# A change to a kernel

A Trainium2 kernel in Tile for eight cores. Each change is traced through the code before it is run; then its result is given, and at the end why.

## The inputs

From the reference program:

~~~python
D_MODEL = 1024
BATCH = 1
SEQ = 512
DEPTH = 1
N_META = 16
CHUNK = 64
EPS = 1e-6
M_HEADS = 4
M_DV = D_MODEL // M_HEADS
M_DQK = M_DV // 2
M_QK = M_HEADS * M_DQK
M_V = M_HEADS * M_DV
CONV_W = 4
F_BIAS = 3.0
G_HEADS = 4
G_DV = D_MODEL // G_HEADS
G_DK = G_DV // 2
G_QK = G_HEADS * G_DK
G_V = G_HEADS * G_DV
G_RANK = 16
G_TAU = 16.0
D_FF = ((8 * D_MODEL + 3 * 256 - 1) // (3 * 256)) * 256
PROJ_WIDTHS = (M_QK, M_QK, M_V, M_HEADS, M_HEADS, M_V, G_QK, G_QK, G_V, G_RANK, G_V, D_MODEL, D_MODEL)
N_PROJ = sum(PROJ_WIDTHS)
kernel_name = 'hybrid_mlstm_gla_block'
_drawn_inputs = setup_float32
def setup_float32(seed: int = 0) -> dict:
    key = jax.random.key(0)
    ks = jax.random.split(key, 24)
    f32 = jnp.float32
    nrm = lambda k, shape, s: jax.random.normal(k, shape, f32) * s
    m_gate_b = jnp.stack([nrm(ks[6], (DEPTH, M_HEADS), 0.01),
                          F_BIAS + nrm(ks[7], (DEPTH, M_HEADS), 0.1)], axis=1)
    return {
        'x': nrm(ks[0], (BATCH, SEQ, D_MODEL), 1.0),
        'meta_tokens': nrm(ks[1], (N_META, D_MODEL), 1.0),
        'norm1_g': 1.0 + nrm(ks[2], (DEPTH, D_MODEL), 0.02),
        'w_in': nrm(ks[3], (DEPTH, D_MODEL, N_PROJ), D_MODEL ** -0.5),
        'conv_w': nrm(ks[4], (DEPTH, CONV_W, 2 * M_QK), CONV_W ** -0.5),
        'conv_b': nrm(ks[5], (DEPTH, 2 * M_QK), 0.01),
        'm_gate_b': m_gate_b,
        'g_a2': nrm(ks[8], (DEPTH, G_RANK, G_QK), G_RANK ** -0.5),
        'g_a2_b': nrm(ks[9], (DEPTH, G_QK), 0.01),
        'm_head_g': 1.0 + nrm(ks[10], (DEPTH, M_HEADS, M_DV), 0.02),
        'g_head_g': 1.0 + nrm(ks[11], (DEPTH, G_HEADS, G_DV), 0.02),
        'w_branch_m': nrm(ks[12], (DEPTH, M_V, D_MODEL), M_V ** -0.5),
        'w_branch_g': nrm(ks[13], (DEPTH, G_V, D_MODEL), G_V ** -0.5),
        'w_out': nrm(ks[14], (DEPTH, D_MODEL, D_MODEL), D_MODEL ** -0.5),
        'norm2_g': 1.0 + nrm(ks[15], (DEPTH, D_MODEL), 0.02),
        'w_ff_gate': nrm(ks[16], (DEPTH, D_MODEL, D_FF), D_MODEL ** -0.5),
        'w_ff_up': nrm(ks[17], (DEPTH, D_MODEL, D_FF), D_MODEL ** -0.5),
        'w_ff_down': nrm(ks[18], (DEPTH, D_FF, D_MODEL), D_FF ** -0.5),
        'final_g': 1.0 + nrm(ks[19], (D_MODEL,), 0.02),
    }
def setup_float32(seed=0):
    import zlib
    import numpy as np
    out = dict(_drawn_inputs(seed))
    spreads = {}
    factors = {'norm1_g': 3.193,
     'conv_b': 64.0,
     'g_a2_b': 39.11,
     'm_head_g': 64.0,
     'g_head_g': 40.166,
     'norm2_g': 11.451,
     'final_g': 22.794}
    for name, (base, spread) in spreads.items():
        noise = np.random.default_rng([zlib.crc32(name.encode()), seed]).standard_normal(out[name].shape)
        drawn = base * np.exp(spread * noise) if base else spread * noise
        out[name] = __import__('jax').numpy.asarray(drawn.astype(out[name].dtype))
    for name, factor in factors.items():
        out[name] = (out[name] * factor).astype(out[name].dtype)
    return out
def setup_inputs():
    return {k: jnp.asarray(v).astype(jnp.bfloat16) for k, v in setup_float32(0).items()}
~~~

## The kernel

This version passes the check below. Lines that stand in the diff are not repeated here, as marked.

~~~python
import math
import numpy as np
import concourse.bass as bass
from concourse import mybir
from concourse.masks import make_identity
AF = mybir.ActivationFunctionType
OP = mybir.AluOpType
BF = mybir.dt.bfloat16
F32 = mybir.dt.float32
G8 = [list(range(8))]
ALL = ("core_a", "core_b", "hbm")
HEAD = ("core_b", "hbm")
NM = 16
T = NM + 512
EPS = 1e-6
DBR = 3080
def input_shard_spec():
    return {
        "g_a2": (None, None, HEAD),
        "g_a2_b": (None, HEAD),
        "m_gate_b": (None, None, HEAD),
        "m_head_g": (None, HEAD, None),
        "g_head_g": (None, HEAD, None),
        "w_branch_m": (None, None, ALL),
        "w_branch_g": (None, None, ALL),
        "w_out": (None, None, ALL),
        "norm2_g": (None, ALL),
        "w_ff_gate": (None, None, ALL),
        "w_ff_up": (None, None, ALL),
        "w_ff_down": (None, ALL, None),
        "final_g": (ALL,),
    }
def kernel(tc, ins, outs):
    nc = tc.nc
    out = outs[0]
    with (
        tc.sbuf_pool(name="cst", bufs=1) as cst,
        tc.sbuf_pool(name="wrk", bufs=2) as wrk,
        tc.psum_pool(name="psA", bufs=4) as psA,
        tc.psum_pool(name="psB", bufs=4) as psB,
    ):
        _body(tc, nc, ins, out, cst, wrk, psA, psB)
def _body(tc, nc, ins, out, cst, wrk, psA, psB):
    mm = nc.tensor.matmul
    V, A, P, S = nc.vector, nc.scalar, nc.gpsimd, nc.sync
    def st(shape, dt, name):
        return cst.tile(shape, dt, name=name)
    def pa(shape=(128, 512), dt=F32, nm="pa"):
        return psA.tile(list(shape), dt, name=nm, tag="pa")
# ... lines 50 to 206 stand in the diff
    Mx = st([128, T], F32, "Mx")
    wrow = st([1, T], F32, "wrow")
    acol = st([128, 5], F32, "acol")
    emc = st([128, 4], F32, "emc")
    qs = st([128, 3 + T], BF, "qs")
    ks = st([128, 3 + T], BF, "ks")
    P.memset(qs[:, 0:3], 0.0)
    P.memset(ks[:, 0:3], 0.0)
    qa = st([128, T], BF, "qa")
    ka = st([128, T], BF, "ka")
    vs = st([128, 4, 256], BF, "vs")
    vm = st([NM, 256], BF, "vm")
    zq = st([128, 4], F32, "zq")
    zk = st([128, 4], F32, "zk")
    Qd = st([128, 512], BF, "Qd")
    Kd = [st([128, NM + 128 * (c + 1)], BF, f"Kd{c}") for c in range(4)]
    E = st([128, 4, 512], BF, "E")
    Em = st([NM, 512], BF, "Em")
    at = st([128, 4, 512], BF, "at")
    atm = st([NM, 512], BF, "atm")
    zrow = st([1, 128], BF, "zrow")
    P.memset(zrow[:], 0.0)
    gate = st([128, 2, 512], BF, "gate")
    yT = [st([128, 2, 256], BF, f"yT{h}") for h in range(2)]
    yall = [st([128, 8, 512], BF, f"yall{h}") for h in range(2)]
    sg = [st([128, 512], BF, f"sg{b}") for b in range(2)]
    mg = [st([128, 256], BF, f"mg{h}") for h in range(2)]
    mall = [st([128, 8, 256], BF, f"mall{h}") for h in range(2)]
    xTo = st([128, 512], BF, "xTo")
    hT = [st([128, 256], F32, f"hT{h}") for h in range(2)]
    pay = [st([128, 260], BF, f"pay{h}") for h in range(2)]
    hall = [st([128, 8, 260], BF, f"hall{h}") for h in range(2)]
    ff = [st([128, 3, 256], BF, f"ff{h}") for h in range(2)]
    part = [st([128, 8, 256], BF, f"part{h}") for h in range(2)]
    recv = [st([128, 8, 256], BF, f"recv{h}") for h in range(2)]
# ... lines 242 to 278 stand in the diff
            a0 = max(j0, 128 * s)
            A.activation(out=E[:, s, a0 : j0 + 256], in_=Mx[:, NM + a0 : NM + j0 + 256], func=AF.Exp, scale=-1.0, bias=acol[:, s : s + 1])
        A.activation(out=Em[:, j0 : j0 + 256], in_=Mx[0:NM, NM + j0 : NM + j0 + 256], func=AF.Exp, scale=-1.0, bias=acol[0:NM, 4:5])
        for c in (2 * hf, 2 * hf + 1):
            P.affine_select(out=E[:, c, 128 * c : 128 * c + 128], in_=E[:, c, 128 * c : 128 * c + 128], pattern=[[1, 128]],
                            compare_op=OP.is_ge, fill=0.0, base=0, channel_multiplier=-1)
    def qk(hf):
# ... lines 286 to 292 stand in the diff
            mm(cp[:, 0:n], cbrm[:, i, :], oneb[0:1, 0:n], start=False, stop=True)
            th = wrk.tile([128, 272], F32, name="th")
            A.activation(out=th[:, 0:n], in_=cp[:, 0:n], func=AF.Tanh, scale=tsc[:], bias=tb[:])
            V.scalar_tensor_tensor(out=dst[:, c0 : c0 + n], in0=th[:, 0:n], scalar=1.0, in1=cp[:, 0:n], op0=OP.add, op1=OP.mult)
    def vproj(tiles):
        for i in tiles:
            n, c0 = (NM, 0) if i == 4 else (128, NM + 128 * i)
            p = pa()
# ... lines 301 to 317 stand in the diff
            j0 = 128 * c
            ex = wrk.tile([128, 128], BF, name="ex")
            A.activation(out=ex[:], in_=nB[:, NM + j0 : NM + j0 + 128], func=AF.Exp, scale=ig16[:, 1:2], bias=zq[:, c : c + 1])
            V.tensor_tensor(out=Qd[:, j0 : j0 + 128], in0=qa[:, NM + j0 : NM + j0 + 128], in1=ex[:], op=OP.mult)
            L = NM + 128 * (c + 1)
            ek = wrk.tile([128, T], BF, name="ek")
            A.activation(out=ek[:, 0:L], in_=nB[:, 0:L], func=AF.Exp, scale=ig16[:, 0:1], bias=zk[:, c : c + 1])
            V.tensor_tensor(out=Kd[c][:], in0=ka[:, 0:L], in1=ek[:, 0:L], op=OP.mult)
            ap_ = pb()
            for s in range(c):
                mm(ap_[:, 128 * s : 128 * s + 128], Kd[c][:, NM + 128 * s : NM + 128 * s + 128], Qd[:, j0 : j0 + 128], start=True, stop=True)
            o = 128 * c
            ks0 = NM + 128 * c
            mm(ap_[:, o : o + 128], zrow[:], zrow[:], start=True, stop=False, skip_group_check=True)
            mm(ap_[0:64, o : o + 128], Kd[c][:, ks0 : ks0 + 64], Qd[:, j0 : j0 + 128], start=False, stop=False, skip_group_check=True)
            mm(ap_[64:128, o + 64 : o + 128], Kd[c][:, ks0 + 64 : ks0 + 128], Qd[:, j0 + 64 : j0 + 128], start=False, stop=True, skip_group_check=True)
            V.tensor_tensor(out=at[:, 0 : c + 1, j0 : j0 + 128], in0=ap_[:, 0 : 128 * (c + 1)].rearrange("p (s j) -> p s j", j=128),
                            in1=E[:, 0 : c + 1, j0 : j0 + 128], op=OP.mult)
            am = pb((128, 128), F32, "am")
            mm(am[0:NM, :], Kd[c][:, 0:NM], Qd[:, j0 : j0 + 128], start=True, stop=True)
            V.tensor_tensor(out=atm[:, j0 : j0 + 128], in0=am[0:NM, :], in1=Em[:, j0 : j0 + 128], op=OP.mult)
    def num(hf):
        j0 = 256 * hf
# ... lines 341 to 351 stand in the diff
        sp_ = pb((128, 8), F32, "sums")
        for j in range(2):
            jj = j0 + 128 * j
            mm(sp_[:, j : j + 1], atm[:, jj : jj + 128], onem[0:NM, :], start=True, stop=False)
            for s in range(2 * hf + j + 1):
                mm(sp_[:, j : j + 1], at[:, s, jj : jj + 128], onem[:], start=False, stop=(s == 2 * hf + j))
            for d in range(2):
                mm(sp_[:, 2 + j : 3 + j], sq[:, d, 128 * j : 128 * j + 128], oneb[:, 0:1], start=(d == 0), stop=(d == 1))
        D = wrk.tile([128, 2], F32, name="D")
        A.activation(out=D[:], in_=sp_[:, 0:2], func=AF.Abs)
        V.tensor_tensor(out=D[:], in0=D[:], in1=emc[:, 2 * hf : 2 * hf + 2], op=OP.max)
        iD = wrk.tile([128, 2], F32, name="iD")
        V.reciprocal(out=iD[:], in_=D[:])
        u = wrk.tile([128, 2], F32, name="uu")
        V.tensor_tensor(out=u[:], in0=sp_[:, 2:4], in1=iD[:], op=OP.mult)
        V.tensor_tensor(out=u[:], in0=u[:], in1=iD[:], op=OP.mult)
        V.tensor_scalar(out=u[:], in0=u[:], scalar1=1.0 / 256.0, scalar2=EPS, op0=OP.mult, op1=OP.add)
        rs = wrk.tile([128, 2], F32, name="rs")
        P.tensor_tensor(out=rs[:], in0=u[:], in1=mhalf[:, 0:2], op=OP.pow)
        V.tensor_tensor(out=rs[:], in0=rs[:], in1=iD[:], op=OP.mult)
        sb = bcast(rs)
        gs = wrk.tile([128, 2, 256], F32, name="gs")
        for d in range(2):
            V.tensor_tensor(out=gs[:, d, :], in0=sb[:, 0:256], in1=gate[:, d, j0 : j0 + 256], op=OP.mult)
        V.tensor_tensor(out=yT[hf][:], in0=np_[:].rearrange("p (d j) -> p d j", d=2), in1=gs[:], op=OP.mult)
    def bcast(col):
        d = wrk.tile([128, 2, 128], F32, name="dgb")
        for j in range(2):
            V.tensor_scalar(out=d[:, j, :], in0=idf[:], scalar1=col[:, j : j + 1], scalar2=None, op0=OP.mult)
        p = pb()
        mm(p[:, 0:256], onesf[:], d[:].rearrange("p a b -> p (a b)"), start=True, stop=True)
        return p
    def mgates(hf):
# ... lines 385 to 401 stand in the diff
        for b, w in enumerate((wbm, wbg)):
# ... lines 403 to 409 stand in the diff
        m2 = wrk.tile([128, 256], F32, name="m2", tag="f1", bufs=10)
        V.scalar_tensor_tensor(out=m2[:], in0=sg[1][:, j0 : j0 + 256], scalar=1.0, in1=ps[1][:, 0:256], op0=OP.add, op1=OP.mult)
        V.tensor_tensor(out=mg[hf][:], in0=m1[:], in1=m2[:], op=OP.add)
    def xown():
        tp = pa((128, 512), BF, "tpo")
        for i in range(4):
            nc.tensor.transpose(tp[:, 128 * i : 128 * i + 128], xo[:, i, :], idb[:])
        A.copy(out=xTo[:], in_=tp[:])
    def wout_h(hf):
        j0 = 256 * hf
        p = pa()
# ... lines 421 to 427 stand in the diff
        A.activation(out=sq[:], in_=src[:], func=AF.Square)
        sp_ = pb((128, 8), F32, "sums2")
        for j in range(2):
            mm(sp_[:, j : j + 1], sq[:, 128 * j : 128 * j + 128], oneb[:, 0:1], start=True, stop=True)
        V.tensor_copy(payload[:, 256:260].bitcast(F32), sp_[:, 0:2])
    def rnorm(allt, name):
        s_ = wrk.tile([128, 2], F32, name=name + "s")
        V.tensor_reduce(out=s_[:], in_=allt[:, :, 256:260].bitcast(F32).rearrange("p r t -> p t r"), op=OP.add, axis=mybir.AxisListType.X)
        V.tensor_scalar(out=s_[:], in0=s_[:], scalar1=1.0 / 1024.0, scalar2=EPS, op0=OP.mult, op1=OP.add)
        r = wrk.tile([128, 2], F32, name=name + "r")
        P.tensor_tensor(out=r[:], in0=s_[:], in1=mhalf[:, 0:2], op=OP.pow)
        return r
    def ffn(hf):
        r2 = rnorm(hall[hf], "r2")
        pbc = bcast(r2)
        V.tensor_copy(r2b[hf][:], pbc[:, 0:256])
        for m in range(3):
            mw = 128 if m < 2 else 96
            pg = pa()
            for k in range(8):
                mm(pg[0:mw, 0:256], wg[:, k, 128 * m : 128 * m + mw], hall[hf][:, k, 0:256], start=(k == 0), stop=(k == 7))
            pu = pa()
            for k in range(8):
                mm(pu[0:mw, 0:256], wu[:, k, 128 * m : 128 * m + mw], hall[hf][:, k, 0:256], start=(k == 0), stop=(k == 7))
            z = wrk.tile([128, 256], F32, name="zf", tag="f1", bufs=10)
            V.tensor_tensor(out=z[0:mw], in0=pg[0:mw, 0:256], in1=r2b[hf][0:mw, :], op=OP.mult)
            t = wrk.tile([128, 256], F32, name="tf", tag="f1", bufs=10)
            A.activation(out=t[0:mw], in_=z[0:mw], func=AF.Tanh, scale=0.5)
            w_ = wrk.tile([128, 256], F32, name="wf", tag="f1", bufs=10)
            V.scalar_tensor_tensor(out=w_[0:mw], in0=t[0:mw], scalar=1.0, in1=z[0:mw], op0=OP.add, op1=OP.mult)
            V.tensor_tensor(out=ff[hf][0:mw, m, :], in0=w_[0:mw], in1=pu[0:mw, 0:256], op=OP.mult)
    def down(hf):
        for c2 in range(4):
            p = pa()
            for e in range(2):
                c = 2 * c2 + e
                for k in range(3):
                    kw = 128 if k < 2 else 96
                    mm(p[:, 256 * e : 256 * e + 256], wd[0:kw, k, 128 * c : 128 * c + 128], ff[hf][0:kw, k, :], start=(k == 0), stop=(k == 2))
            dst = part[hf][:, 2 * c2 : 2 * c2 + 2, :]
            src = p[:].rearrange("p (a j) -> p a j", a=2)
            if c2 % 2 == 0:
                A.copy(out=dst, in_=src)
            else:
                V.tensor_copy(dst, src)
    def final_sum(hf):
        p = pa()
        for r in range(8):
            mm(p[:, 0:256], idb[:], recv[hf][:, r, :], start=(r == 0), stop=(r == 7))
        t = wrk.tile([128, 256], F32, name="fs", tag="f1", bufs=10)
        V.scalar_tensor_tensor(out=t[:], in0=p[:, 0:256], scalar=0.5, in1=r2b[hf][:], op0=OP.mult, op1=OP.mult)
        h2 = wrk.tile([128, 256], F32, name="h2", tag="f1", bufs=10)
# ... lines 480 to 486 stand in the diff
        V.tensor_copy(pay2[hf][:, 0:256], tp[:])
    def emit(hf):
        rf = rnorm(oall[hf], "rf")
        for j in range(2):
            o = wrk.tile([128, 8, 128], BF, name="ot")
            src = oall[hf][:, :, 128 * j : 128 * j + 128]
            if j == 0:
                V.tensor_scalar(out=o[:], in0=src, scalar1=rf[:, j : j + 1], scalar2=None, op0=OP.mult)
            else:
# ... lines 496 to 529 stand in the diff
        ag(hall[0], pay[0], 3)
        branch(1)
        ag(mall[1], mg[1], 4)
        ffn(0)
# ... lines 534 to 548 stand in the diff
~~~

## The check

Each version is built for the chip and then run in the instruction-level simulator with its race detector on. The run must end, and the outputs must be finite and agree with the reference within bounds. A version can fail by a data race, a semaphore race, a deadlock, NaN or inf, wrong values, a read of memory that it has not written, or a refusal by the build. The simulator fills memory that was never written with NaN and refuses most reads of bytes that still belong to an earlier tile. Tile gives a tile its slot at its first write; tiles of one tag take their slots in the order in which the code first writes them, while other ready work may be reordered; a deadlock over slots is found when the kernel is built.

## Change 1, to the kernel above

~~~diff
--- before.py
+++ after.py
@@ -50,157 +50,170 @@
     def pb(shape=(128, 512), dt=F32, nm="pb"):
         return psB.tile(list(shape), dt, name=nm, tag="pb")
     x, w_in = ins["x"], ins["w_in"]
+    A.preload_act_table_set("softplus_and_others")
+    dum = st([128, 512], BF, "dum")
+    V.memset(dum[:], 1.0)
     xm = st([NM, 1024], BF, "xm")
     xt = [st([128, 1024], BF, f"xt{i}") for i in range(4)]
-    A.dma_start(out=xt[0][:], in_=x[0, 0:128, :])
-    A.dma_start(out=xm[:], in_=ins["meta_tokens"][:, :])
-    A.dma_start(out=xt[1][:], in_=x[0, 128:256, :])
-    A.dma_start(out=xt[2][:], in_=x[0, 256:384, :])
-    A.dma_start(out=xt[3][:], in_=x[0, 384:512, :])
+    S.dma_start(out=xt[0][:], in_=x[0, 0:128, :])
+    S.dma_start(out=xt[1][:], in_=x[0, 128:256, :])
     pid = S.partition_id()
     isg = pid // 4
     hh = pid % 4
     base = S.snap(isg * DBR + hh * 128)
     base2 = S.snap(isg * DBR + hh * 256)
     ooff = S.snap(isg * 3088 + hh * 256 + 2056)
-    h128 = S.snap(hh * 128)
+    soff = S.snap(isg * DBR + 2048)
     p128 = S.snap(pid * 128)
-    tab = np.zeros((8, 128, 2), np.float32)
-    tab[:4, :, 0] = 1.0
-    tab[4:, :, 1] = 1.0
-    sel = np.zeros((8, 40, 256), np.float32)
+    pidp = P.partition_id()
+    h128 = P.snap((pidp % 4) * 128)
+    import ml_dtypes
+    tab = np.zeros((8, 128, 258), np.float32)
+    tab[:4, :, 256] = 1.0
+    tab[4:, :, 257] = 1.0
     for c in range(4):
-        sel[c, 36 + c, 0:128] = 1.0
-        sel[c, 32 + c, 128:256] = 1.0
-    import ml_dtypes
-    tab_d = nc.inline_tensor(tab, name="tabf")
-    sel_d = nc.inline_tensor(sel.astype(ml_dtypes.bfloat16), name="tabs")
-    def wload(eng, name, ncols, src, segs=None):
+        tab[c, 4 + c, 0:128] = 1.0
+        tab[c, c, 128:256] = 1.0
+    tab_d = nc.inline_tensor(tab.astype(ml_dtypes.bfloat16), name="tabs")
+    def wload(eng, name, ncols, src):
         t = st([128, 8, ncols], BF, name)
         eng.dma_start(out=t[:], in_=src.rearrange("(k p) n -> p k n", p=128))
         return t
-    g1 = st([128, 8], BF, "g1")
+    def wload2(eng, name, src):
+        t = st([128, 4, 2, 128], BF, name)
+        eng.dma_start(out=t[:], in_=src.rearrange("(r p d) n -> p r d n", p=128, d=2))
+        return t
+    prm = st([18, 128], BF, "prm")
+    tb_ = st([128, 258], BF, "tb_")
+    ga2 = st([16, 128], BF, "ga2")
+    brow = st([33, 132], BF, "brow")
+    cbr = st([1, 2, 128], BF, "cbr")
+    hgm = st([128, 2], BF, "hgm")
+    hgg = st([128, 2], BF, "hgg")
     with nc.allow_non_contiguous_dma("small params"):
-        S.dma_start(out=g1[:], in_=ins["norm1_g"][0, :].rearrange("(k p) -> p k", p=128))
-        wsm = st([128, 8, 40], BF, "wsm")
-        P.memset(wsm[:], 0.0)
-        S.dma_start(out=wsm[:, :, 0:16], in_=w_in[0, :, 5128:5144].rearrange("(k p) n -> p k n", p=128))
-        S.dma_start(out=wsm[:, :, 32:40], in_=w_in[0, :, 2048:2056].rearrange("(k p) n -> p k n", p=128))
+        A.dma_start(out=prm[0:8, :], in_=ins["norm1_g"][0, :].rearrange("(k p) -> k p", p=128))
+        A.dma_start(out=xm[:], in_=ins["meta_tokens"][:, :])
+        A.dma_start(out=prm[16:17, :], in_=ins["norm2_g"][0:1, :])
+        A.dma_start(out=prm[17:18, :], in_=ins["final_g"][:].unsqueeze(0))
+        S.dma_start(out=tb_[:], in_=tab_d[bass.ds(pid, 1), :, :].rearrange("a p c -> p (a c)"))
+        wsm = wload(S, "wsm", 16, w_in[0, :, bass.ds(soff, 16)])
+        for qk_ in range(2):
+            P.dma_start(out=prm[8 + 4 * qk_ : 12 + 4 * qk_, :], in_=ins["conv_w"][0, :, bass.ds(h128 + 512 * qk_, 128)])
+        P.dma_start(out=ga2[:], in_=ins["g_a2"][0, :, :])
+        P.dma_start(out=brow[32:33, 0:128], in_=ins["g_a2_b"][0:1, :])
+        P.dma_start(out=brow[32:33, 128:130], in_=ins["m_gate_b"][:, :, 0])
+        for qk_ in range(2):
+            P.dma_start(out=cbr[:, qk_, :], in_=ins["conv_b"][0:1, bass.ds(h128 + 512 * qk_, 128)])
+        P.dma_start(out=hgm[:], in_=ins["m_head_g"][0, 0, :].rearrange("(p d) -> p d", d=2))
+        P.dma_start(out=hgg[:], in_=ins["g_head_g"][0, 0, :].rearrange("(p d) -> p d", d=2))
+        S.dma_start(out=xt[2][:], in_=x[0, 256:384, :])
         wq = wload(S, "wq", 128, w_in[0, :, bass.ds(base, 128)])
-        flg = st([128, 2], F32, "flg")
-        S.dma_start(out=flg[:], in_=tab_d[bass.ds(pid, 1), :, :].rearrange("a p c -> p (a c)"))
-        Lz = st([65, 256], BF, "Lz")
-        P.memset(Lz[:], 0.0)
-        S.dma_start(out=Lz[32:40, :], in_=sel_d[bass.ds(pid, 1), 32:40, :].rearrange("a p c -> p (a c)"))
-        ga2 = st([16, 128], BF, "ga2")
-        S.dma_start(out=ga2[:], in_=ins["g_a2"][0, :, :])
-        brow = st([65, 132], BF, "brow")
-        S.dma_start(out=brow[64:65, 0:128], in_=ins["g_a2_b"][0:1, :])
-        S.dma_start(out=brow[64:65, 128:130], in_=ins["m_gate_b"][:, :, 0])
+        S.dma_start(out=xt[3][:], in_=x[0, 384:512, :])
         wk = wload(S, "wk", 128, w_in[0, :, bass.ds(base + 512, 128)])
-        cw = st([128, 2, 4], BF, "cw")
-        for qk in range(2):
-            S.dma_start(out=cw[:, qk, :], in_=ins["conv_w"][0, :, bass.ds(h128 + 512 * qk, 128)].rearrange("t p -> p t"))
-        cbr = st([1, 2, 128], BF, "cbr")
-        cbc = st([128, 2], BF, "cbc")
-        for qk in range(2):
-            S.dma_start(out=cbr[:, qk, :], in_=ins["conv_b"][0:1, bass.ds(h128 + 512 * qk, 128)])
-            S.dma_start(out=cbc[:, qk : qk + 1], in_=ins["conv_b"][0, bass.ds(h128 + 512 * qk, 128)].unsqueeze(1))
         wv = wload(S, "wv", 256, w_in[0, :, bass.ds(base2 + 1024, 256)])
         wo = wload(S, "wo", 256, w_in[0, :, bass.ds(ooff, 256)])
-        hgm = st([128, 2], BF, "hgm")
-        hgg = st([128, 2], BF, "hgg")
-        S.dma_start(out=hgm[:], in_=ins["m_head_g"][0, 0, :].rearrange("(d p) -> p d", p=128))
-        S.dma_start(out=hgg[:], in_=ins["g_head_g"][0, 0, :].rearrange("(d p) -> p d", p=128))
         wgm = wload(S, "wgm", 128, w_in[0, :, bass.ds(p128 + 6168, 128)])
         wgg = wload(S, "wgg", 128, w_in[0, :, bass.ds(p128 + 7192, 128)])
-        wbm = wload(S, "wbm", 128, ins["w_branch_m"][0, :, :])
-        wbg = wload(S, "wbg", 128, ins["w_branch_g"][0, :, :])
+        wbm = wload2(S, "wbm", ins["w_branch_m"][0, :, :])
+        wbg = wload2(S, "wbg", ins["w_branch_g"][0, :, :])
         wout = wload(S, "wout", 128, ins["w_out"][0, :, :])
         xo = st([128, 4, 128], BF, "xo")
         S.dma_start(out=xo[:], in_=x[0, :, bass.ds(p128, 128)].rearrange("(i p) c -> p i c", p=128))
-        g2 = st([128, 1], BF, "g2")
-        S.dma_start(out=g2[:], in_=ins["norm2_g"][0, :].unsqueeze(1))
-        gf = st([128, 1], BF, "gf")
-        S.dma_start(out=gf[:], in_=ins["final_g"][:].unsqueeze(1))
         wg = wload(S, "wg", 352, ins["w_ff_gate"][0, :, :])
         wu = wload(S, "wu", 352, ins["w_ff_up"][0, :, :])
         wd = st([128, 3, 1024], BF, "wd")
         S.dma_start(out=wd[:, 0:2, :], in_=ins["w_ff_down"][0, 0:256, :].rearrange("(k p) n -> p k n", p=128))
         S.dma_start(out=wd[0:96, 2, :], in_=ins["w_ff_down"][0, 256:352, :])
+    def warm(n, w=512):
+        p = pa()
+        for _ in range(n):
+            mm(p[:, 0:w], dum[:, 0:128], dum[:, 0:w], start=True, stop=True)
     idb = st([128, 128], BF, "idb")
     make_identity(nc, idb[:])
-    idf = st([128, 128], F32, "idf")
-    V.tensor_copy(idf[:], idb[:])
-    onesf = st([128, 128], F32, "onesf")
-    V.memset(onesf[:], 1.0)
-    oneb = st([128, 528], BF, "oneb")
-    V.memset(oneb[:], 1.0)
     mhalf = st([128, 4], F32, "mhalf")
     P.memset(mhalf[:], -0.5)
+    onesf = st([128, 128], F32, "onesf")
+    oneb = st([128, 528], BF, "oneb")
+    Lz = st([33, 256], BF, "Lz")
+    sm = st([33, T], BF, "sm")
+    ss1 = st([128, 5], F32, "ss1")
+    r1 = st([128, 5], F32, "r1")
+    V.memset(ss1[:], 1.0)
+    V.memset(oneb[:], 1.0)
+    V.memset(sm[:], 1.0)
+    V.memset(Lz[:], 0.0)
+    V.memset(onesf[:], 1.0)
+    warm(9)
+    xT = st([128, 8, T], BF, "xT")
+    pcol = st([128, 18], F32, "pcol")
+    tpp = pb((128, 18), BF, "tpp")
+    nc.tensor.transpose(tpp[:], prm[:], idb[0:18, 0:18])
+    V.tensor_copy(pcol[:], tpp[:])
+    g1 = pcol[:, 0:8]
+    g2f, gff = pcol[:, 16:17], pcol[:, 17:18]
+    def xprep(i):
+        src, n, c0 = (xm, NM, 0) if i == 4 else (xt[i], 128, NM + 128 * i)
+        junk = wrk.tile([128, 1024], BF, name="junk")
+        A.activation(out=junk[0:n, :], in_=src[:], func=AF.Square, scale=1.0 / 32.0, accum_out=ss1[0:n, i : i + 1])
+        u = wrk.tile([128, 1], F32, name="u1")
+        P.tensor_scalar(out=u[0:n], in0=ss1[0:n, i : i + 1], scalar1=EPS, scalar2=None, op0=OP.add)
+        P.tensor_tensor(out=r1[0:n, i : i + 1], in0=u[0:n], in1=mhalf[0:n, 0:1], op=OP.pow)
+        xs = wrk.tile([128, 1024], BF, name="xs")
+        V.tensor_scalar(out=xs[0:n, :], in0=src[:], scalar1=r1[0:n, i : i + 1], scalar2=None, op0=OP.mult)
+        tp = pa((128, 8, 128), BF, "tp")
+        for k in range(8):
+            nc.tensor.transpose(tp[:, k, 0:n], xs[0:n, k * 128 : (k + 1) * 128], idb[0:n, 0:n])
+        V.tensor_tensor(out=xT[:, :, c0 : c0 + n], in0=tp[:, :, 0:n], in1=g1.unsqueeze(2).broadcast_to([128, 8, n]), op=OP.mult)
+    HC = ((0, 272), (272, 256))
+    def proj(w, m0, m1, c0, n, step=1):
+        p = pa()
+        for k in range(8):
+            mm(p[0 : (m1 - m0 + step - 1) // step, 0:n], w[:, k, m0:m1:step], xT[:, k, c0 : c0 + n], start=(k == 0), stop=(k == 7))
+        return p
+    def smproj(hf):
+        c0, n = HC[hf]
+        p = proj(wsm, 0, 16, c0, n)
+        A.copy(out=sm[0:16, c0 : c0 + n], in_=p[0:16, 0:n])
+    for i in (0, 4, 1):
+        xprep(i)
+    smproj(0)
+    for i in (2, 3):
+        xprep(i)
+    smproj(1)
+    flg = st([128, 2], F32, "flg")
+    V.tensor_copy(flg[:], tb_[:, 256:258])
     ism, isgc = flg[:, 0:1], flg[:, 1:2]
-    onem = st([128, 1], BF, "onem")
-    P.tensor_copy(onem[:], ism)
+    V.scalar_tensor_tensor(out=Lz[0:16, 0:128], in0=ga2[:], scalar=flg[0:16, 1:2], in1=tb_[0:16, 0:128], op0=OP.mult, op1=OP.add)
+    V.tensor_copy(Lz[0:16, 128:256], tb_[0:16, 128:256])
+    bsel = st([33, 2], F32, "bsel")
+    V.tensor_scalar(out=bsel[32:33, :], in0=brow[32:33, 128:130], scalar1=flg[32:33, 0:1], scalar2=None, op0=OP.mult)
+    V.tensor_scalar(out=Lz[32:33, 0:128], in0=brow[32:33, 0:128], scalar1=flg[32:33, 1:2], scalar2=bsel[32:33, 1:2], op0=OP.mult, op1=OP.add)
+    V.tensor_scalar(out=Lz[32:33, 128:256], in0=oneb[32:33, 0:128], scalar1=bsel[32:33, 0:1], scalar2=None, op0=OP.mult)
     ig16 = st([128, 2], F32, "ig16")
     V.tensor_scalar(out=ig16[:, 0:1], in0=isgc, scalar1=1.0 / 16.0, scalar2=None, op0=OP.mult)
     V.tensor_scalar(out=ig16[:, 1:2], in0=isgc, scalar1=-1.0 / 16.0, scalar2=None, op0=OP.mult)
-    V.tensor_scalar(out=Lz[0:16, 0:128], in0=ga2[:], scalar1=flg[0:16, 1:2], scalar2=None, op0=OP.mult)
-    bsel = st([65, 2], F32, "bsel")
-    V.tensor_scalar(out=bsel[64:65, :], in0=brow[64:65, 128:130], scalar1=flg[64:65, 0:1], scalar2=None, op0=OP.mult)
-    V.tensor_scalar(out=Lz[64:65, 0:128], in0=brow[64:65, 0:128], scalar1=flg[64:65, 1:2], scalar2=bsel[64:65, 1:2], op0=OP.mult, op1=OP.add)
-    V.tensor_scalar(out=Lz[64:65, 128:256], in0=oneb[64:65, 0:128], scalar1=bsel[64:65, 0:1], scalar2=None, op0=OP.mult)
     cwe = st([128, 2, 4], F32, "cwe")
-    V.tensor_scalar(out=cwe[:], in0=cw[:], scalar1=ism, scalar2=None, op0=OP.mult)
+    V.tensor_scalar(out=cwe[:], in0=pcol[:, 8:16].rearrange("p (a b) -> p a b", a=2), scalar1=ism, scalar2=None, op0=OP.mult)
     V.tensor_scalar(out=cwe[:, :, 3], in0=cwe[:, :, 3], scalar1=isgc, scalar2=None, op0=OP.add)
     dg = st([128, 8, 128], BF, "dg")
     for j in range(8):
-        V.tensor_scalar(out=dg[:, j, :], in0=idb[:], scalar1=cwe[:, j // 4, j % 4 : j % 4 + 1], scalar2=None, op0=OP.mult)
+        P.tensor_scalar(out=dg[:, j, :], in0=idb[:], scalar1=cwe[:, j // 4, j % 4 : j % 4 + 1], scalar2=None, op0=OP.mult)
     cbrm = st([1, 2, 128], BF, "cbrm")
     V.tensor_scalar(out=cbrm[:], in0=cbr[:], scalar1=flg[0:1, 0:1], scalar2=None, op0=OP.mult)
     tsc = st([128, 1], F32, "tsc")
-    V.tensor_scalar(out=tsc[:], in0=ism, scalar1=0.5, scalar2=None, op0=OP.mult)
+    P.tensor_scalar(out=tsc[:], in0=ism, scalar1=0.5, scalar2=None, op0=OP.mult)
     tb = st([128, 1], F32, "tb")
-    V.tensor_scalar(out=tb[:], in0=isgc, scalar1=20.0, scalar2=None, op0=OP.mult)
+    P.tensor_scalar(out=tb[:], in0=isgc, scalar1=20.0, scalar2=None, op0=OP.mult)
     ca = st([128, 2], F32, "ca")
     cb = st([128, 2], F32, "cb")
-    V.tensor_scalar(out=ca[:], in0=hgg[:], scalar1=isgc, scalar2=0.5, op0=OP.mult, op1=OP.mult)
-    V.tensor_scalar(out=cb[:], in0=hgm[:], scalar1=ism, scalar2=0.5, op0=OP.mult, op1=OP.mult)
-    epst = st([128, 2], F32, "epst")
-    P.memset(epst[:], EPS)
+    P.tensor_scalar(out=ca[:], in0=hgg[:], scalar1=isgc, scalar2=0.5, op0=OP.mult, op1=OP.mult)
+    P.tensor_scalar(out=cb[:], in0=hgm[:], scalar1=ism, scalar2=0.5, op0=OP.mult, op1=OP.mult)
+    idf = st([128, 128], F32, "idf")
+    P.tensor_copy(idf[:], idb[:])
+    onem = st([128, 1], BF, "onem")
+    P.tensor_copy(onem[:], ism)
     cq = math.log(0.5 * 128 ** -0.5)
     ck = math.log(0.5)
-    xT = st([128, 8, T], BF, "xT")
-    r1 = st([128, 5], F32, "r1")
-    ss1 = st([128, 5], F32, "ss1")
-    V.memset(ss1[:], 1.0)
-    rbc = st([128, T], F32, "rbc")
-    def xprep(i):
-        src, n, c0 = (xm, NM, 0) if i == 4 else (xt[i], 128, NM + 128 * i)
-        junk = wrk.tile([128, 1024], BF, name="junk")
-        A.activation(out=junk[0:n, :], in_=src[:], func=AF.Square, accum_out=ss1[0:n, i : i + 1])
-        tp = pa((128, 8, 128), BF, "tp")
-        for k in range(8):
-            nc.tensor.transpose(tp[:, k, 0:n], src[:, k * 128 : (k + 1) * 128], idb[0:n, 0:n])
-        V.tensor_tensor(out=xT[:, :, c0 : c0 + n], in0=tp[:, :, 0:n], in1=g1[:].unsqueeze(2).broadcast_to([128, 8, n]), op=OP.mult)
-        u = wrk.tile([128, 1], F32, name="u1")
-        V.tensor_scalar(out=u[0:n], in0=ss1[0:n, i : i + 1], scalar1=1.0 / 1024.0, scalar2=EPS, op0=OP.mult, op1=OP.add)
-        P.tensor_tensor(out=r1[0:n, i : i + 1], in0=u[0:n], in1=mhalf[0:n, 0:1], op=OP.pow)
-        d = wrk.tile([128, 128], F32, name="dgr")
-        V.tensor_scalar(out=d[0:n, 0:n], in0=idf[0:n, 0:n], scalar1=r1[0:n, i : i + 1], scalar2=None, op0=OP.mult)
-        rp = pb((128, 128), F32, "rp")
-        mm(rp[:, 0:n], onesf[0:n, :], d[0:n, 0:n], start=True, stop=True)
-        A.copy(out=rbc[:, c0 : c0 + n], in_=rp[:, 0:n])
-    for i in (0, 4, 1, 2, 3):
-        xprep(i)
-    HC = ((0, 272), (272, 256))
-    def proj(w, m0, m1, c0, n):
-        p = pa()
-        for k in range(8):
-            mm(p[0 : m1 - m0, 0:n], w[:, k, m0:m1], xT[:, k, c0 : c0 + n], start=(k == 0), stop=(k == 7))
-        return p
-    sm = st([65, T], BF, "sm")
-    P.memset(sm[:], 0.0)
-    P.memset(sm[64:65, :], 1.0)
     sp = st([128, T], F32, "sp")
     nB = st([128, T], F32, "nB")
     al = st([128, T], F32, "al")
@@ -242,37 +255,37 @@
     pay2 = [st([128, 260], BF, f"payo{h}") for h in range(2)]
     oall = [st([128, 8, 260], BF, f"oall{h}") for h in range(2)]
     r2b = [st([128, 256], F32, f"r2b{h}") for h in range(2)]
-    def gates_chain():
-        for c0, n in HC:
-            p = proj(wsm, 0, 40, c0, n)
-            V.tensor_tensor(out=sm[0:40, c0 : c0 + n], in0=p[0:40, 0:n], in1=rbc[0:40, c0 : c0 + n], op=OP.mult)
+    def softplus_all():
+        last = None
         for c0, n in HC:
             zp = pb()
             mm(zp[:, 0:n], Lz[:, 0:128], sm[:, c0 : c0 + n], start=True, stop=True)
-            A.activation(out=sp[:, c0 : c0 + n], in_=zp[:, 0:n], func=AF.Softplus, scale=-1.0)
-        for hf, (c0, n) in enumerate(HC):
-            V.tensor_tensor_scan(out=nB[:, c0 : c0 + n], data0=oneb[:, 0:n], data1=sp[:, c0 : c0 + n],
-                                 initial=0.0 if hf == 0 else nB[:, c0 - 1 : c0], op0=OP.mult, op1=OP.add)
-            ip = pb()
-            mm(ip[:, 0:n], Lz[:, 128:256], sm[:, c0 : c0 + n], start=True, stop=True)
-            V.scalar_tensor_tensor(out=al[:, c0 : c0 + n], in0=nB[:, c0 : c0 + n], scalar=ism, in1=ip[:, 0:n], op0=OP.mult, op1=OP.add)
-            V.tensor_tensor_scan(out=Mx[:, c0 : c0 + n], data0=oneb[:, 0:n], data1=al[:, c0 : c0 + n],
-                                 initial=0.0 if hf == 0 else Mx[:, c0 - 1 : c0], op0=OP.mult, op1=OP.max)
-            V.scalar_tensor_tensor(out=wrow[:, c0 : c0 + n], in0=nB[0:1, c0 : c0 + n], scalar=flg[0:1, 0:1], in1=Mx[0:1, c0 : c0 + n], op0=OP.mult, op1=OP.subtract)
-            tp = pb((128, 8), F32, "tcol")
-            for j in range(2):
-                t0 = NM + 256 * hf + 128 * j
-                mm(tp[:, j : j + 1], al[0:1, t0 : t0 + 128], onesf[0:1, 0:1], start=True, stop=True)
-                mm(tp[:, 2 + j : 3 + j], wrow[0:1, t0 : t0 + 128], onesf[0:1, 0:1], start=True, stop=True)
-            if hf == 0:
-                mm(tp[0:NM, 4:5], al[0:1, 0:NM], onesf[0:1, 0:1], start=True, stop=True)
-                V.tensor_copy(acol[0:NM, 4:5], tp[0:NM, 4:5])
-            V.tensor_copy(acol[:, 2 * hf : 2 * hf + 2], tp[:, 0:2])
-            A.activation(out=emc[:, 2 * hf : 2 * hf + 2], in_=tp[:, 2:4], func=AF.Exp)
-            for c in (2 * hf, 2 * hf + 1):
-                m = NM + 128 * c + 63
-                V.tensor_scalar(out=zq[:, c : c + 1], in0=nB[:, m : m + 1], scalar1=ig16[:, 0:1], scalar2=cq, op0=OP.mult, op1=OP.add)
-                V.tensor_scalar(out=zk[:, c : c + 1], in0=nB[:, m : m + 1], scalar1=ig16[:, 1:2], scalar2=ck, op0=OP.mult, op1=OP.add)
+            last = A.activation(out=sp[:, c0 : c0 + n], in_=zp[:, 0:n], func=AF.Softplus, scale=-1.0)
+        return last.ins
+    def chain(hf):
+        c0, n = HC[hf]
+        V.tensor_tensor_scan(out=nB[:, c0 : c0 + n], data0=oneb[:, 0:n], data1=sp[:, c0 : c0 + n],
+                             initial=0.0 if hf == 0 else nB[:, c0 - 1 : c0], op0=OP.mult, op1=OP.add)
+        ip = pb()
+        mm(ip[:, 0:n], Lz[:, 128:256], sm[:, c0 : c0 + n], start=True, stop=True)
+        V.scalar_tensor_tensor(out=al[:, c0 : c0 + n], in0=nB[:, c0 : c0 + n], scalar=ism, in1=ip[:, 0:n], op0=OP.mult, op1=OP.add)
+        V.tensor_tensor_scan(out=Mx[:, c0 : c0 + n], data0=oneb[:, 0:n], data1=al[:, c0 : c0 + n],
+                             initial=0.0 if hf == 0 else Mx[:, c0 - 1 : c0], op0=OP.mult, op1=OP.max)
+        V.scalar_tensor_tensor(out=wrow[:, c0 : c0 + n], in0=nB[0:1, c0 : c0 + n], scalar=flg[0:1, 0:1], in1=Mx[0:1, c0 : c0 + n], op0=OP.mult, op1=OP.subtract)
+        tp = pb((128, 8), F32, "tcol")
+        for j in range(2):
+            t0 = NM + 256 * hf + 128 * j
+            mm(tp[:, j : j + 1], al[0:1, t0 : t0 + 128], onesf[0:1, 0:1], start=True, stop=True)
+            mm(tp[:, 2 + j : 3 + j], wrow[0:1, t0 : t0 + 128], onesf[0:1, 0:1], start=True, stop=True)
+        if hf == 0:
+            mm(tp[0:NM, 4:5], al[0:1, 0:NM], onesf[0:1, 0:1], start=True, stop=True)
+            V.tensor_copy(acol[0:NM, 4:5], tp[0:NM, 4:5])
+        V.tensor_copy(acol[:, 2 * hf : 2 * hf + 2], tp[:, 0:2])
+        A.activation(out=emc[:, 2 * hf : 2 * hf + 2], in_=tp[:, 2:4], func=AF.Exp)
+        for c in (2 * hf, 2 * hf + 1):
+            m = NM + 128 * c + 63
+            V.tensor_scalar(out=zq[:, c : c + 1], in0=nB[:, m : m + 1], scalar1=ig16[:, 0:1], scalar2=cq, op0=OP.mult, op1=OP.add)
+            V.tensor_scalar(out=zk[:, c : c + 1], in0=nB[:, m : m + 1], scalar1=ig16[:, 1:2], scalar2=ck, op0=OP.mult, op1=OP.add)
     def weights_E(hf):
         j0 = 256 * hf
         for s in range(2 * hf + 2):
@@ -286,7 +299,7 @@
         c0, n = HC[hf]
         for i, (w, buf, dst) in enumerate(((wq, qs, qa), (wk, ks, ka))):
             p = proj(w, 0, 128, c0, n)
-            V.tensor_tensor(out=buf[:, 3 + c0 : 3 + c0 + n], in0=p[:, 0:n], in1=rbc[:, c0 : c0 + n], op=OP.mult)
+            A.copy(out=buf[:, 3 + c0 : 3 + c0 + n], in_=p[:, 0:n])
             cp = pb()
             for t in range(4):
                 mm(cp[:, 0:n], dg[:, 4 * i + t, :], buf[:, c0 + t : c0 + t + n], start=(t == 0), stop=False)
@@ -301,17 +314,15 @@
             for k in range(8):
                 mm(p[0:n, 0:256], xT[:, k, c0 : c0 + n], wv[:, k, :], start=(k == 0), stop=(k == 7))
             dst = vm[:] if i == 4 else vs[:, i, :]
-            A.activation(out=dst, in_=p[0:n, 0:256], func=AF.Copy, scale=r1[0:n, i : i + 1])
+            A.copy(out=dst, in_=p[0:n, 0:256])
     def ogate(hf):
         j0 = 256 * hf
         for d in range(2):
-            p = proj(wo, 128 * d, 128 * d + 128, NM + j0, 256)
-            z = wrk.tile([128, 256], F32, name="zo", tag="f1", bufs=10)
-            V.tensor_tensor(out=z[:], in0=p[:, 0:256], in1=rbc[:, NM + j0 : NM + j0 + 256], op=OP.mult)
+            p = proj(wo, d, 256, NM + j0, 256, 2)
             t = wrk.tile([128, 256], F32, name="to", tag="f1", bufs=10)
-            A.activation(out=t[:], in_=z[:], func=AF.Tanh, scale=0.5)
+            A.activation(out=t[:], in_=p[:, 0:256], func=AF.Tanh, scale=0.5)
             z2 = wrk.tile([128, 256], F32, name="zo2", tag="f1", bufs=10)
-            V.tensor_scalar(out=z2[:], in0=z[:], scalar1=ca[:, d : d + 1], scalar2=cb[:, d : d + 1], op0=OP.mult, op1=OP.add)
+            V.tensor_scalar(out=z2[:], in0=p[:, 0:256], scalar1=ca[:, d : d + 1], scalar2=cb[:, d : d + 1], op0=OP.mult, op1=OP.add)
             V.scalar_tensor_tensor(out=gate[:, d, j0 : j0 + 256], in0=t[:], scalar=1.0, in1=z2[:], op0=OP.add, op1=OP.mult)
     def att(hf):
         for c in (2 * hf, 2 * hf + 1):
@@ -341,11 +352,11 @@
         np_ = pb()
         for d in range(2):
             o = 256 * d
-            mm(np_[:, o : o + 256], vm[:, 128 * d : 128 * d + 128], atm[:, j0 : j0 + 256], start=True, stop=False, skip_group_check=True)
+            mm(np_[:, o : o + 256], vm[:, d:256:2], atm[:, j0 : j0 + 256], start=True, stop=False, skip_group_check=True)
             smax = 2 * hf + 1
             for s in range(smax + 1):
                 a0 = max(0, 128 * s - j0)
-                mm(np_[:, o + a0 : o + 256], vs[:, s, 128 * d : 128 * d + 128], at[:, s, j0 + a0 : j0 + 256],
+                mm(np_[:, o + a0 : o + 256], vs[:, s, d:256:2], at[:, s, j0 + a0 : j0 + 256],
                    start=False, stop=(s == smax), skip_group_check=True)
         sq = wrk.tile([128, 2, 256], BF, name="sq")
         A.activation(out=sq[:], in_=np_[:].rearrange("p (d j) -> p d j", d=2), func=AF.Square)
@@ -385,17 +396,7 @@
         j0 = 256 * hf
         for b, w in enumerate((wgm, wgg)):
             p = proj(w, 0, 128, NM + j0, 256)
-            z = wrk.tile([128, 256], F32, name="zg", tag="f1", bufs=10)
-            V.tensor_tensor(out=z[:], in0=p[:, 0:256], in1=rbc[:, NM + j0 : NM + j0 + 256], op=OP.mult)
-            A.activation(out=sg[b][:, j0 : j0 + 256], in_=z[:], func=AF.Tanh, scale=0.5)
-    cc = None
-    sems = None
-    def ag(dst, src, k):
-        d_, s_ = dst[:], src[:]
-        if src.shape[-1] == 260:
-            d_, s_ = d_.bitcast(mybir.dt.uint16), s_.bitcast(mybir.dt.uint16)
-        i = cc.remote_dma_broadcast_einops(d_, s_, remote_sem=sems[k], repeat="R p f -> S p R f")
-        cc.wait_inc(sems[k], i, acquire=[dst[:]])
+            A.activation(out=sg[b][:, j0 : j0 + 256], in_=p[:, 0:256], func=AF.Tanh, scale=0.5)
     def branch(hf):
         j0 = 256 * hf
         ps = []
@@ -403,7 +404,7 @@
             p = pa()
             for k in range(8):
                 r, d = 4 * b + k // 2, k % 2
-                mm(p[:, 0:256], w[:, k, :], yall[hf][:, r, 256 * d : 256 * d + 256], start=(k == 0), stop=(k == 7))
+                mm(p[:, 0:256], w[:, k // 2, k % 2, :], yall[hf][:, r, 256 * d : 256 * d + 256], start=(k == 0), stop=(k == 7))
             ps.append(p)
         m1 = wrk.tile([128, 256], F32, name="m1", tag="f1", bufs=10)
         V.scalar_tensor_tensor(out=m1[:], in0=sg[0][:, j0 : j0 + 256], scalar=1.0, in1=ps[0][:, 0:256], op0=OP.add, op1=OP.mult)
@@ -421,7 +422,7 @@
         for k in range(8):
             mm(p[:, 0:256], wout[:, k, :], mall[hf][:, k, :], start=(k == 0), stop=(k == 7))
         V.scalar_tensor_tensor(out=hT[hf][:], in0=p[:, 0:256], scalar=0.5, in1=xTo[:, j0 : j0 + 256], op0=OP.mult, op1=OP.add)
-        V.tensor_scalar(out=pay[hf][:, 0:256], in0=hT[hf][:], scalar1=g2f[:], scalar2=None, op0=OP.mult)
+        V.tensor_scalar(out=pay[hf][:, 0:256], in0=hT[hf][:], scalar1=g2f, scalar2=None, op0=OP.mult)
         tailsum(hT[hf], pay[hf])
     def tailsum(src, payload):
         sq = wrk.tile([128, 256], BF, name="sq2")
@@ -480,7 +481,7 @@
         V.tensor_tensor(out=h2[:], in0=t[:], in1=hT[hf][:], op=OP.add)
         tailsum(h2, pay2[hf])
         hg = wrk.tile([128, 256], BF, name="hg")
-        V.tensor_scalar(out=hg[:], in0=h2[:], scalar1=gff[:], scalar2=None, op0=OP.mult)
+        V.tensor_scalar(out=hg[:], in0=h2[:], scalar1=gff, scalar2=None, op0=OP.mult)
         tp = pa((128, 256), BF, "tpf")
         for j in range(2):
             nc.tensor.transpose(tp[:, 128 * j : 128 * j + 128], hg[:, 128 * j : 128 * j + 128], idb[:])
@@ -496,34 +497,38 @@
                 A.activation(out=o[:], in_=src, func=AF.Copy, scale=rf[:, j : j + 1])
             t0 = 256 * hf + 128 * j
             S.dma_start(out=out[0, t0 : t0 + 128, :], in_=o[:].rearrange("p a b -> p (a b)"))
-    g2f = st([128, 1], F32, "g2f")
-    V.tensor_copy(g2f[:], g2[:])
-    gff = st([128, 1], F32, "gff")
-    V.tensor_copy(gff[:], gf[:])
-    shared = [t[:] for L in (yall, mall, hall, recv, oall) for t in L]
-    with tc.collective(replica_groups=G8, shared_outs=shared, sems=10) as cc:
-        sems = cc.sems
-        gates_chain()
+    def rest(cc, sems):
+        def agy(hf, k):
+            i = cc.remote_dma_broadcast_einops(yall[hf][:], yT[hf][:].rearrange("p d j -> p (d j)"), remote_sem=sems[k], repeat="R p f -> S p R f")
+            cc.wait_inc(sems[k], i, acquire=[yall[hf][:]])
+        def ag(dst, src, k):
+            d_, s_ = dst[:], src[:]
+            if src.shape[-1] == 260:
+                d_, s_ = d_.bitcast(mybir.dt.uint16), s_.bitcast(mybir.dt.uint16)
+            i = cc.remote_dma_broadcast_einops(d_, s_, remote_sem=sems[k], repeat="R p f -> S p R f")
+            cc.wait_inc(sems[k], i, acquire=[dst[:]])
+        def a2a(hf, k):
+            i = cc.remote_dma_broadcast_einops(recv[hf][:], part[hf][:], remote_sem=sems[k], rearrange="R p S f -> S p R f")
+            cc.wait_inc(sems[k], i, acquire=[recv[hf][:]])
+        chain(0)
         qk(0)
+        weights_E(0)
         vproj((4, 0, 1))
-        weights_E(0)
         ogate(0)
         att(0)
         num(0)
-        for hf in range(1):
-            i = cc.remote_dma_broadcast_einops(yall[0][:], yT[0][:].rearrange("p d j -> p (d j)"), remote_sem=sems[0], repeat="R p f -> S p R f")
-            cc.wait_inc(sems[0], i, acquire=[yall[0][:]])
+        agy(0, 0)
+        chain(1)
         qk(1)
+        weights_E(1)
         vproj((2, 3))
-        weights_E(1)
-        mgates(0)
         ogate(1)
         att(1)
         num(1)
+        agy(1, 2)
+        mgates(0)
         branch(0)
         ag(mall[0], mg[0], 1)
-        i = cc.remote_dma_broadcast_einops(yall[1][:], yT[1][:].rearrange("p d j -> p (d j)"), remote_sem=sems[2], repeat="R p f -> S p R f")
-        cc.wait_inc(sems[2], i, acquire=[yall[1][:]])
         mgates(1)
         xown()
         wout_h(0)
@@ -534,15 +539,18 @@
         wout_h(1)
         ag(hall[1], pay[1], 5)
         down(0)
-        i = cc.remote_dma_broadcast_einops(recv[0][:], part[0][:], remote_sem=sems[6], rearrange="R p S f -> S p R f")
-        cc.wait_inc(sems[6], i, acquire=[recv[0][:]])
+        a2a(0, 6)
         ffn(1)
         final_sum(0)
         ag(oall[0], pay2[0], 7)
         down(1)
-        i = cc.remote_dma_broadcast_einops(recv[1][:], part[1][:], remote_sem=sems[8], rearrange="R p S f -> S p R f")
-        cc.wait_inc(sems[8], i, acquire=[recv[1][:]])
+        a2a(1, 8)
         emit(0)
         final_sum(1)
         ag(oall[1], pay2[1], 9)
         emit(1)
+    shared = [t[:] for L in (yall, mall, hall, recv, oall) for t in L]
+    with tc.collective(replica_groups=G8, shared_outs=shared, sems=10) as cc:
+        sems = cc.sems
+        with tc.issue_after(softplus_all()):
+            rest(cc, sems)
~~~

### Trace

1. Hunks in order.
 - Hunk 1: adds an activation-table preload, `dum`, `prm`, `tb_`, `pcol`, `xs`, `warm` and `wload2`. It shrinks `wsm` to 16 columns and `sm`/`Lz`/`brow` to 33 rows. It moves parameter DMAs to the A and P queues and some operations to P. It drops `rbc`, `dgr`, `cw`, `cbc`, `g1`, `g2`, `gf`, `epst`.
 - Hunk 2: splits `gates_chain` into `softplus_all` and `chain(hf)`.
 - Hunks 3 to 5: remove the `rbc` and `r1` factors; `vs`, `vm` and `wo` are read with column step 2.
 - Hunks 6 to 9: `mgates` loses `rbc`, `branch` takes 4-D weights, `g2f`/`gff` become views of `pcol`.
 - Hunks 10 and 11: drop the `g2f`/`gff` tiles, move the communication helpers into `rest`, which runs under `tc.issue_after(...)`, and reorder some calls.

2. Does `prm` have every row written before its transpose? Rows 0:8 take norm1_g, 8:12 and 12:16 the two conv_w slices, 16 norm2_g, 17 final_g. All 18 rows are covered. The output `tpp` is [128,18] bf16, an even run, so the paired 2-byte transpose writes stay aligned. `pcol[:, 8:16]` viewed as (a=2, b=4) puts tap t of projection qk at 8+4qk+t, which matches `dg[:, 4 * i + t, :]`.

3. Do the small gates select the right columns? `soff` is 2048 for cores 0-3 and 3080+2048=5128 for cores 4-7, the old two starts. For core c, `tab[c, 4 + c, 0:128]` picks the forget column and `tab[c, c, 128:256]` the input column. Cores 4-7 have zeros there and get `ga2` instead. Columns 8:16 on cores 0-3 carry other projections, but their `Lz` rows are zero. Rows 16:32 of `sm` are 1.0 against zero `Lz` rows, and row 32 is the bias row. Nothing is unwritten.

4. Is normalisation still applied once? `Square` with scale 1/32 accumulates sum/1024, P adds EPS and takes the power -0.5, and `xs` carries `r1` into `xT`. All projections read `xT`, and every printed use of `rbc` has gone. That agrees with the old product.

5. Does the step-2 layout match? `(256 - 0 + 1)//2` is 128 and `(256 - 1 + 1)//2` is 128. Partition p of plane d holds column 2p+d in `wo`, `vs`, `vm`, and in `hgm` through `"(p d) -> p d"`. `wload2` maps row 256r+2p+d to `[p, r, d]`. In `branch`, k=0 reads r=0,d=0; k=3 reads r=1,d=1; k=7 reads r=3,d=1, plus 4b for `yall`. Consistent.

6. Is `chain(1)` late for any reader? `att(0)` for c=1 needs `nB` column 16+128+63=207, below 272, and Kd length 272, so `chain(0)` suffices. `weights_E(1)` follows `chain(1)`. The issue-after edges point to the last Softplus, which needs only `sm` and `Lz`, both produced before; no cycle appears. `warm` writes a `pa` tile that nobody reads, and its operand `dum` is memset.

7. Does it still fit? The Trainium skill's SBUF page gives 224 KiB less 16 KiB of descriptor scratch, 208 KiB = 212992 bytes per partition. `cst` has one buffer per name, so names do not share. Bytes, rounded up to 32:
 - `dum` 1024, `xm` and `xt` 10240: 11264.
 - `prm` 256, `tb_` 544, `ga2` 256, `brow` 288, `cbr` 512, `hgm`/`hgg` 64: 13184.
 - `wsm` 256, the nine weights `wq` to `wout` 22528: 35968.
 - `xo` 1024, `wg` and `wu` 11264, `wd` 6144: 54400.
 - `idb` 256, `mhalf` 32, `onesf` 512, `oneb` 1056, `Lz` 512, `sm` 1056, `ss1`/`r1` 64: 57888.
 - `xT` 8448, `pcol` 96: 66432.
 - `dg` 2048, `cbrm` 512, `idf` 512, nine tiny tiles 288: 69792.
 - `sp`, `nB`, `al`, `Mx`, `wrow` 10560: 80352.
 - `acol`, `emc` 64, `qs`/`ks` 2176, `qa`/`ka` 2112: 84704.
 - `vs` 2048, `vm` 512, `zq`/`zk` 64, `Qd` 1024, `Kd` 2688: 91040.
 - `E` 4096, `Em` 1024, `at` 4096, `atm` 1024, `zrow` 256: 101536.
 - `gate` 2048, `yT` 2048, `yall` 16384: 122016.
 - `sg` 2048, `mg` 1024, `mall` 8192, `xTo` 1024: 134304.
 - `hT` 2048, `pay` 1088, `hall` 8320, `ff` 3072, `part` 8192, `recv` 8192: 165216.
 - `pay2` 1088, `oall` 8320, `r2b` 2048: 176672.

8. `wrk`, one buffer each: `junk` 2048, `u1` 32, `xs` 2048, `th` 1088, `ex` 256, `ek` 1056, `sq` 1024, `D`/`iD`/`uu`/`rs` 128, `gs` 2048, `dgb` 1024, `sq2` 512, four norm columns 128, `hg` 512, `ot` 2048. That is 13952, twice 27904. Tag `f1` adds 10 × 1024 = 10240. The pool is 38144, and the total 176672 + 38144 = 214816, which exceeds 212992 by 1824.

9. Does the same sum accept the old kernel? Removing `dum`, `prm`, `tb_`, `pcol` and two `xs` takes 6016. Restoring `rbc` 2112, two `dgr` 1024, 384 of `wsm` and eight tiny tiles 256 adds 3776. The old total is 212576, under the limit by 416. Growth is 2240 bytes, more than that room. Could the rounding account for the excess? Exact sizes save about 1 KiB over all tiny tiles, less than 1824. The overrun survives.

10. Operand legality elsewhere: the added P operations read only SBUF; `z2` reads one PSUM input with SBUF pointer scalars; the row-32 operands all start at partition 32. No refusal arises from these. The table preload by name is a builder matter that the Trainium skill does not settle.

11. Weighing: dataflow, layout and ordering agree with the earlier kernel throughout. The one disagreement is space: the doubled `xs`, `dum`, `tb_` and `prm` outgrow what `rbc` and `dgr` gave back. Allocation is met at build time, before any instruction runs. The forecast is a refusal for lack of SBUF, with the remaining doubt resting on the exact usable limit.

Verdict before the run: the build refuses it (chance of passing: 33 in 100).

### Result

The version was refused by the build.

~~~text
ValueError: Not enough space for pool "wrk" with 37.25 kb per partition, max_allocated=0 in MemoryType.SB. There was 35.3125 kb per partition left
Pool allocated at kernel.py:45
~~~

## Trying a fix

Step 8 found this fault: its 38144 bytes for `wrk` are the message's 37.25 kb, against 35.3125 kb left. The gap is 1984 bytes. `junk` dies with `xprep` and `ot` starts in `emit`, both 2048 bytes, so one tag can hold both.

~~~diff
--- before.py
+++ after.py
@@ -154,5 +154,5 @@
     def xprep(i):
         src, n, c0 = (xm, NM, 0) if i == 4 else (xt[i], 128, NM + 128 * i)
-        junk = wrk.tile([128, 1024], BF, name="junk")
+        junk = wrk.tile([128, 1024], BF, name="junk", tag="jo")
         A.activation(out=junk[0:n, :], in_=src[:], func=AF.Square, scale=1.0 / 32.0, accum_out=ss1[0:n, i : i + 1])
         u = wrk.tile([128, 1], F32, name="u1")
@@ -490,5 +490,5 @@
         rf = rnorm(oall[hf], "rf")
         for j in range(2):
-            o = wrk.tile([128, 8, 128], BF, name="ot")
+            o = wrk.tile([128, 8, 128], BF, name="ot", tag="jo")
             src = oall[hf][:, :, 128 * j : 128 * j + 128]
             if j == 0:
~~~

The shared tag `jo` keeps two buffers of 2048 bytes, so `wrk` falls by 4096 bytes to 33.25 kb, leaving 2.0625 kb. All five `junk` tiles are written before any `ot`, and nothing reads `junk`, so slot reuse forms no cycle. The remaining risk is a fault the allocation error hid, such as the table preload by name or the `issue_after` edges; the traced dataflow otherwise agrees. Chance of passing: 84 in 100.

The patched version passed the check.

The run confirms that the reused slots make room: the build accepts the patched version and it passes the check, though it was not run on a chip. The patch cures the fault for the check and keeps every part of the change. It gives up at most some freedom in when the first two `ot` tiles may be written, since each waits for the last `junk` tiles, written far earlier. `xs`, also 2048 bytes with two buffers, could share with `ot` instead.

## Why change 1 failed

The rule is the message's: a pool must fit whole in what the other pools leave. The Trainium skill's SBUF page, with roughly 208 KiB usable per partition, agrees. `cst` has one buffer and every `st` tile its own name, so each tile keeps its bytes throughout, and a short-lived tile in `wrk` keeps its slots too unless another shares its tag. Before the change, the same scheme stayed just inside the limit, and only that small room protected these lines.

On a chip. The build refuses this version, so no program exists and nothing reaches a chip.

The trace in hindsight. The forecast was right, by the right cause; steps 7 and 8 decided it, and step 9 tied it to the growth. Step 8's excess of 1824 is too small: the message gives 1984. If the limit is 212992, another 160 bytes are held by something that the sum does not count. Step 9's room of 416 would then be 256, if the earlier kernel held them too (inferred, not run).

Step 11's doubt about the usable limit is settled as far as the refusal goes. Step 10's doubt about the preload by name closes too: the patched version keeps it.

To carry over. When a change adds or enlarges tiles in a kernel close to the SBUF limit, add up the growth of all its pools that are open together in padded bytes, each tag once at its largest tile times its buffers. For pools that are open together, the growth must fit in what their removed or smaller tiles return plus the room that was left.
